# A change to a kernel

A Trainium2 kernel in Tile. Each change is traced through the code before it is run; then its result is given, and at the end why.

## The inputs

From the reference program:

~~~python
D_MODEL = 1024
BATCH = 1
SEQ = 512
DEPTH = 1
GRID_W = 64
CTX_LEN = 256
N_MIX_GROUPS = 4
D_GROUP = D_MODEL // N_MIX_GROUPS
D_MIX = N_MIX_GROUPS * D_GROUP
A_HEADS = 4
A_QK = 32
A_V = D_GROUP // A_HEADS
Q_BLOCK = 128
ROPE_BASE = 10000.0
B_HEADS = 4
B_DIM = D_GROUP // B_HEADS
WIN_R = 8
WIN_C = 16
POOL_SIZES = (2, 4, 8, 16)
POOL_CH = D_GROUP // len(POOL_SIZES)
HY_CH = D_GROUP
HY_ORDER = 2
HY_SHORT = 3
HY_BANDS = 16
HY_EMB = 1 + 2 * HY_BANDS
HY_HIDDEN = 64
HY_SIN_FREQ = 1.0
HY_MIN_DECAY = math.log(1e-2) / 1.5
HY_MAX_DECAY = math.log(1e-2) / 0.3
D_IN = 2 * A_HEADS * 2 * A_QK + A_HEADS * A_V + 3 * B_HEADS * B_DIM + D_GROUP + (HY_ORDER + 1) * HY_CH
N_EXPERTS = 16
N_EXPERT_GROUPS = 4
TOPK_GROUPS = 1
TOP_K = 2
D_EXPERT = 512
EPS = 1e-6
kernel_name = 'hybrid_diffusion_parallel_heads_moe'
F32 = jnp.float32
_drawn_inputs = setup_inputs
def setup_inputs(seed: int = 0) -> dict:
    key = jax.random.key(seed)
    ks = iter(jax.random.split(key, 40))
    def nrm(shape, s):
        return s * jax.random.normal(next(ks), shape, F32)
    return {
        'x': nrm((BATCH, SEQ, D_MODEL), 1.0),
        'c': nrm((BATCH, D_MODEL), 1.0),
        'ctx': nrm((BATCH, CTX_LEN, D_MODEL), 1.0),
        'c_ctx': nrm((D_MODEL,), 1.0),
        'norm1_g': 1.0 + nrm((DEPTH, D_MODEL), 0.1),
        'norm2_g': 1.0 + nrm((DEPTH, D_MODEL), 0.1),
        'ada_w': nrm((DEPTH, D_MODEL, 6 * D_MODEL), 0.5 * D_MODEL ** -0.5),
        'ada_b': nrm((DEPTH, 6 * D_MODEL), 0.02),
        'w_in': nrm((DEPTH, D_MODEL, D_IN), D_MODEL ** -0.5),
        'w_out': nrm((DEPTH, D_MIX, D_MODEL), D_MIX ** -0.5),
        'a_lambda': nrm((DEPTH, 4, A_QK), 0.1),
        'a_subln_g': 1.0 + nrm((DEPTH, A_V), 0.1),
        'b_rpb': nrm((DEPTH, B_HEADS, 2 * WIN_R - 1, 2 * WIN_C - 1), 0.1),
        'pool_w': nrm((DEPTH, len(POOL_SIZES), POOL_CH, POOL_CH), POOL_CH ** -0.5),
        'pool_scale': 1.0 + nrm((DEPTH, D_GROUP), 0.1),
        'hy_short_w': nrm((DEPTH, HY_SHORT, (HY_ORDER + 1) * HY_CH), 0.5),
        'hy_short_b': nrm((DEPTH, (HY_ORDER + 1) * HY_CH), 0.02),
        'hy_f_w1': nrm((DEPTH, HY_EMB, HY_HIDDEN), HY_EMB ** -0.5),
        'hy_f_b1': nrm((DEPTH, HY_HIDDEN), 0.1),
        'hy_f_w2': nrm((DEPTH, HY_HIDDEN, HY_HIDDEN), HY_HIDDEN ** -0.5),
        'hy_f_b2': nrm((DEPTH, HY_HIDDEN), 0.1),
        'hy_f_w3': nrm((DEPTH, HY_HIDDEN, HY_ORDER * 2 * HY_CH), HY_HIDDEN ** -0.5),
        'hy_f_b3': nrm((DEPTH, HY_ORDER * 2 * HY_CH), 0.1),
        'hy_skip': nrm((DEPTH, HY_ORDER, HY_CH), 0.5),
        'router_w': nrm((D_MODEL, N_EXPERTS), D_MODEL ** -0.5),
        'router_b': nrm((N_EXPERTS,), 0.01),
        'moe_w1': nrm((DEPTH, N_EXPERTS, D_MODEL, D_EXPERT), D_MODEL ** -0.5),
        'moe_w3': nrm((DEPTH, N_EXPERTS, D_MODEL, D_EXPERT), D_MODEL ** -0.5),
        'moe_w2': nrm((DEPTH, N_EXPERTS, D_EXPERT, D_MODEL), D_EXPERT ** -0.5),
        'final_g': 1.0 + nrm((D_MODEL,), 0.1),
    }
def setup_inputs(seed=0):
    import zlib
    import numpy as np
    out = dict(_drawn_inputs(seed))
    spreads = {}
    factors = {'a_lambda': 8.0, 'b_rpb': 32.416, 'a_subln_g': 3.203, 'pool_scale': 3.227}
    for name, (base, spread) in spreads.items():
        noise = np.random.default_rng([zlib.crc32(name.encode()), seed]).standard_normal(out[name].shape)
        drawn = base * np.exp(spread * noise) if base else spread * noise
        out[name] = jnp.asarray(drawn.astype(out[name].dtype))
    for name, factor in factors.items():
        out[name] = (out[name] * factor).astype(out[name].dtype)
    return out
~~~

## The kernel

This version passes the check below. Parts that the changes do not touch are left out, as marked.

~~~python
import math
from contextlib import ExitStack
import concourse.bass as bass
import concourse.tile as tile
from concourse import mybir
from concourse._compat import with_exitstack
F32 = mybir.dt.float32
F32R = mybir.dt.float32r
I32 = mybir.dt.int32
AF = mybir.ActivationFunctionType
ALU = mybir.AluOpType
AX = mybir.AxisListType
PSUM = bass.MemoryType.PSUM
DRAM = bass.MemoryType.DRAM
S = 512
CTX = 256
D = 1024
NE = 16
# ... lines 19 to 29 left out
C_ID, C_ROT, C_BONE, C_ONES, C_LT = 0, 128, 256, 384, 512
# ... lines 31 to 40 left out
def tile_hybrid_block(ctx, tc, ins, out):
    nc = tc.nc
    V, A, G, T, SY = nc.vector, nc.scalar, nc.gpsimd, nc.tensor, nc.sync
    def open_pool(name, side=None, space=None):
        st = ExitStack()
        kw = {"space": space} if space is not None else {"reuse_waits": "tile"}
        if side is not None:
            kw["side"] = side
        return st.enter_context(tc.tile_pool(name=name, bufs=1, **kw)), st
    def classes(pool, *sizes):
        def get(shape, dt, name, bufs=None):
            n = 4 * math.prod(shape[1:])
            for size, cnt in sizes:
                if n <= size:
                    return pool.tile(shape, dt, tag=f"c{size}", name=name, bufs=cnt)
            raise ValueError(name)
        return get
    def f(ap):
        return ap.bitcast(F32)
    def split(hi, lo, src, eng=None):
        A.copy(hi, src)
        (eng or V).tensor_sub(lo, src, f(hi))
    def mm3(ps, a, b, start, stop):
        T.matmul(ps, a[0], b[0], start=start, stop=False)
        T.matmul(ps, a[0], b[1], start=False, stop=False)
        T.matmul(ps, a[1], b[0], start=False, stop=stop)
    cst, _s = open_pool("cst", "left")
# ... lines 68 to 72 left out
    dr = ctx.enter_context(tc.tile_pool(name="dr", bufs=1, space=DRAM))
    NRAW, NWH = 2, 2
    class Weights:
        def __init__(self, srcs, ahead=2, tags=("raw",)):
            self.srcs, self.ahead, self.tags = srcs, ahead, tags
            self.raw, self.hi, self.n = {}, {}, 0
        def load(self, upto):
            for i in range(len(self.raw), min(upto, len(self.srcs))):
                tag = self.tags[i % len(self.tags)]
                pool = rawp if tag == "raw" else wsp
                t = pool.tile([128, 2048], F32, tag=tag, name="raw", bufs=2)
                SY.dma_start(t, self.srcs[i][0])
                self.raw[i] = t
        def split(self, upto):
            for i in range(len(self.hi), min(upto, len(self.srcs))):
                self.load(i + 1)
                if not self.srcs[i][1]:
                    self.hi[i] = None
                    continue
                hi = wsp.tile([128, 2048], F32R, tag="wh", name="wh", bufs=NWH)
                lo = wsp.tile([128, 2048], F32R, tag="wl", name="wl", bufs=NWH)
                split(hi, lo, self.raw[i], self.srcs[i][1])
                self.hi[i] = [hi, lo]
        def next(self):
            i = self.n
            self.n += 1
            self.load(i + 1 + self.ahead)
            self.split(i + 1)
            if self.hi[i] is None:
                return self.raw[i]
            return self.hi[i]
    def run(g):
        for _ in g:
            pass
    def weave_n(main, fill):
        for n in main:
            for _ in range(n):
                next(fill, None)
        run(fill)
# ... lines 112 to 122 left out
    bone = ca[:, C_BONE:C_BONE + 128]
    ones = ca[:, C_ONES:C_ONES + 128]
# ... lines 125 to 131 left out
    vec = cst.tile([128, ins["vec"].shape[1]], F32, name="vec")
    SY.dma_start(vec, ins["vec"])
    n1g, adab, shw, shb, psc, sub_g = (vec[:, 0:8], vec[:, 8:24], vec[:, 24:42], vec[:, 42:48],
# ... lines 135 to 137 left out
    cvec = cst.tile([128, 8, 2], F32, name="cvec")
    SY.dma_start(cvec, ins["cc"])
    w1s = cst.tile([33, 64], F32, name="w1s")
    G.dma_start(w1s, ins["hw1"])
    w2s = cst.tile([64, 66], F32, name="w2s")
    G.dma_start(w2s, ins["hw2"])
    epsb = cst.tile([128, 1], F32, name="epsb")
    V.memset(epsb, EPS)
    xd, cd = ins["x"], ins["ctx"]
    yd = dr.tile([1024, 1024], F32, name="yd")
    kspec = dr.tile([2, 2, 128, 4, 256], F32, name="kspec")
    qd = dr.tile([2, 256, 512], F32, name="qd")
# ... lines 150 to 157 stand in the diff
    hld = dr.tile([512, 1024], F32, name="hld")
# ... lines 159 to 165 stand in the diff
        return pst.tile(list(shape), F32, tag="t", name=name, bufs=2)
    W1 = Weights([(ins["ada1"][c], None) for c in range(8)] + [(ins["w_in"][9], G)], ahead=5,
                 tags=("raw", "wh", "wl"))
    htp, htp_s = open_pool("htp", "right")
    hT = [[htp.tile([128, 4, 512], F32R, name=f"ht{q}{i}") for i in range(2)] for q in range(2)]
    hC = [htp.tile([128, 8, 256], F32R, name=f"hc{q}") for q in range(2)]
    dftp, dftp_s = open_pool("dftp", "left")
    t1, t1_s = open_pool("t1", "right")
    def rstd_of(dst, ssq, n):
        A.activation(dst, ssq, AF.Sqrt, scale=1.0 / n, bias=epsb)
        V.reciprocal(dst, dst)
    def load_x(src, nt):
        xs = []
        for j in range(nt):
            t = t1.tile([128, 1024], F32, tag="xin", name="xin", bufs=6)
            SY.dma_start(t, src[j * 128:(j + 1) * 128, :])
            xs.append(t)
        return xs
    def norm_x(xs):
        nt = len(xs)
        rs = t1.tile([128, nt], F32, name=f"rs{nt}")
        for j in range(nt):
            s1 = t1.tile([128, 1024], F32, tag="xsq", name="xsq", bufs=1)
            A.activation(s1, xs[j], AF.Square, accum_out=rs[:, j:j + 1])
        rstd_of(rs, rs, 1024.0)
# ... lines 191 to 197 stand in the diff
    SY.dma_start(w3s, ins["hw3"])
# ... lines 199 to 204 stand in the diff
    for ft in range(2):
        for q in range(2):
            G.dma_start(dftf[ft][q], ins["dftf"][:, ft, q])
    def sine(dst, p, bias):
        u = fw([64, 512], F32, "su")
        k = fw([64, 512], F32, "sk")
        V.tensor_scalar(u, p, bias, None, op0=ALU.add)
        V.tensor_scalar(k, u, TWO_PI_INV, MAGIC, op0=ALU.mult, op1=ALU.add)
        V.tensor_scalar(k, k, MAGIC, None, op0=ALU.subtract)
        V.scalar_tensor_tensor(u, k, -PI_A, u, op0=ALU.mult, op1=ALU.add)
        V.scalar_tensor_tensor(u, k, -PI_B, u, op0=ALU.mult, op1=ALU.add)
        V.scalar_tensor_tensor(u, k, -PI_C, u, op0=ALU.mult, op1=ALU.add)
        V.tensor_scalar(u, u, PI_MAX, -PI_MAX, op0=ALU.min, op1=ALU.max)
        A.activation(dst, u, AF.Sin)
    def filters():
        p = xbank("f1", (64, 512))
        T.matmul(p, w1s, zt, start=True, stop=True)
        yield 0
        h1 = fw([64, 512], F32, "h1")
        sine(h1, p, w2s[:, 64:65])
        yield 1
        p = xbank("f2", (64, 512))
        T.matmul(p, w2s[:, 0:64], h1, start=True, stop=True)
        h2 = fw([65, 512], F32, "h2")
# ... lines 229 to 251 stand in the diff
            V.tensor_scalar_mul(rn, rn, 1.0 / 512.0)
            hsp = {nm: [fw([128, 4, 256], F32R, f"h{nm}{q}") for q in range(2)] for nm in "sd"}
            for nm, op in (("s", ALU.add), ("d", ALU.subtract)):
                t = fw([128, 4, 256], F32, "hsd")
                G.tensor_tensor(t, hh[:, :, 0, :], hh[:, :, 1, :], op=op)
                split(hsp[nm][0], hsp[nm][1], t)
            yield 1
            for ft in range(2):
                fwd = dftf[ft]
                pk = []
                for m in range(4):
                    p = xbank("fk", (128, 256))
                    for st in range(2):
                        j = (m % 2) * 2 + st
                        mm3(p, [w[:, st, m, :] for w in fwd], [w[:, j] for w in hsp["s" if m < 2 else "d"]],
                            st == 0, st == 1)
                    if m % 2 == 0:
                        t2 = fw([128, 2, 256], F32, "fk")
# ... lines 270 to 276 stand in the diff
                G.tensor_add(k[:, 1, :], pk[1][:, 0], pk[1][:, 1])
                G.tensor_sub(k[:, 2, :], pk[0][:, 0], pk[0][:, 1])
                G.tensor_sub(k[:, 3, :], pk[1][:, 1], pk[1][:, 0])
                G.dma_start(kspec[n, ft], k)
    sl = cst.tile([128, 8, 2], F32, name="sl")
    A.activation(sl, cvec, AF.Silu)
    pm = pst.tile([128, 32], F32, name="pm")
    md = cst.tile([128, 16, 2], F32, name="md")
    m1 = cst.tile([128, 8, 2], F32, name="m1")
    def ada1():
        for c in range(8):
            t = W1.next().rearrange("p (k n) -> p k n", k=8)
            p = jbank("ad", (2, 256))
            for k in range(8):
                T.matmul(p, sl[:, k, :], t[:, k, :], start=(k == 0), stop=(k == 7))
            r = t1.tile([2, 256], F32, tag="adr", name="adr", bufs=1)
            A.copy(r, p)
            for m in range(2):
                mt = c * 2 + m
                T.transpose(pm[:, mt * 2:mt * 2 + 2], r[:, m * 128:(m + 1) * 128], ident[0:2, 0:2])
# ... lines 297 to 301 left out
    def modulate(xs, vi):
        nt = len(xs)
        n = nt * 128
        for k in range(8):
            p = tbank("xt")
            for j in range(nt):
                T.transpose(p[:, j * 128:(j + 1) * 128], xs[j][:, k * 128:(k + 1) * 128], ident)
            hf = t1.tile([128, 512], F32, tag="hf", name="hf", bufs=2)
# ... lines 310 to 313 left out
            A.activation(hi, p[:, :n], AF.Identity, scale=m1[:, k, vi:vi + 1], bias=md[:, k, vi:vi + 1])
            V.tensor_scalar(hf[:, :n], p[:, :n], m1[:, k, vi:vi + 1], md[:, k, vi:vi + 1], op0=ALU.mult, op1=ALU.add)
# ... lines 316 to 318 left out
    weave_n(filters(), ada1())
# ... lines 320 to 322 left out
    run(modulate(xs_l, 0))
    W1.split(9)
    run(modulate(xs_c, 1))
    fp_s.close()
    t1_s.close()
# ... lines 328 to 334 stand in the diff
        for m in range(2):
            pl = jbank("pl")
            for k in range(8):
                mm3(pl, [t[:, k, m * 128:(m + 1) * 128] for t in w], [hT[q][k // 4][:, k % 4, :] for q in range(2)],
                    k == 0, k == 7)
                if k % 2 == 1:
                    yield
            pc = None
            if with_ctx:
                pc = jbank("pc", (128, 256))
                for k in range(8):
                    mm3(pc, [t[:, k, m * 128:(m + 1) * 128] for t in w], [hC[q][:, k, :] for q in range(2)],
                        k == 0, k == 7)
                    if k % 4 == 3:
                        yield
            if m == 0:
                W.split(W.n + 1)
            use(m, pl, pc)
    def proj_N(W, use):
        w = [t.rearrange("p (k n) -> p k n", k=8) for t in W.next()]
        for j in range(6):
            p = jbank("pn", (128, 256))
            for k in range(8):
                a = ([hT[q][k // 4][:, k % 4, j * 128:(j + 1) * 128] for q in range(2)] if j < 4 else
                     [hC[q][:, k, (j - 4) * 128:(j - 3) * 128] for q in range(2)])
                mm3(p, a, [t[:, k, :] for t in w], k == 0, k == 7)
                if k % 4 == 3:
                    yield
            if j == 2:
                W.split(W.n + 1)
            use(j, p)
    def put_mix(get, kt_, src):
        t = get([128, 2, 512], F32R, "mx")
        split(t[:, 0], t[:, 1], src)
        SY.dma_start(mixd[kt_ // 2, :, :, kt_ % 2, :], f(t[:]))
    hp_, hp_s = open_pool("hp", "left")
    hw = classes(hp_, (2048, 4), (4096, 3), (8192, 3))
    x1T = hp_.tile([128, 4, 256], F32, name="x1T")
    x2c = hp_.tile([128, 2, 512], F32, name="x2c")
    dfti = [[hp_.tile([128, 2, 2, 256], F32R, name=f"inv{par}{q}") for q in range(2)] for par in range(2)]
    pw_, pw_s = open_pool("pw", "right")
    pw = classes(pw_, (2048, 4), (4096, 1), (6144, 1))
    vt = hw([128, 2, 4, 256], F32R, "vt")
    def short_conv(u, g, m, pl):
        hb = pw([128, 512], F32, "hb")
        A.copy(hb.rearrange("p (r c) -> p c r", r=8), pl.rearrange("p (c r) -> p c r", r=8))
        ct = g * 2 + m
        A.activation(u, hb, AF.Identity, scale=shw[:, 6 + ct:7 + ct], bias=shb[:, ct:ct + 1])
        V.scalar_tensor_tensor(u[:, 1:512], hb[:, 0:511], shw[:, ct:ct + 1], u[:, 1:512], op0=ALU.mult, op1=ALU.add)
        V.scalar_tensor_tensor(u[:, 0:511], hb[:, 1:512], shw[:, 12 + ct:13 + ct], u[:, 0:511], op0=ALU.mult,
                               op1=ALU.add)
# ... lines 386 to 391 left out
    def use_v(m, pl, pc):
        u = pw([128, 512], F32, "hu")
        short_conv(u, 2, m, pl)
        p = tr_time(u)
        split(vt[:, 0, :, m * 128:(m + 1) * 128], vt[:, 1, :, m * 128:(m + 1) * 128], p)
    def use_x1(m, pl, pc):
        u = pw([128, 512], F32, "hu")
        short_conv(u, 0, m, pl)
        p = tr_time(u)
        A.copy(x1T[:, :, m * 128:(m + 1) * 128], p)
    def use_x2(m, pl, pc):
        short_conv(x2c[:, m, :], 1, m, pl)
    W2.load(1)
    run(proj_T(W1, False, use_v))
    for par in range(2):
        for q in range(2):
            G.dma_start(dfti[par][q], ins["dfti"][:, par, q])
    def spectra(n, src, ys, n0, n1):
        for ft in range(2):
# ... lines 411 to 417 stand in the diff
                        mm3(pp[:, cs * 256:(cs + 1) * 256],
                            [w[:, st, cs * 2 + par, :] for w in fwd],
                            [src[:, q, par * 2 + st, :] for q in range(2)], st == 0, st == 1)
            es = hw([128, 512], F32, "es")
            A.copy(es, pe)
            uu = hw([128, 512], F32, "uu")
            vv = hw([128, 512], F32, "vv")
            V.tensor_add(uu, es, po)
            V.tensor_sub(vv, es, po)
            yield n0 if ft == 0 else n1 // 2
# ... lines 428 to 495 left out
    def use_aqk(dst, rope):
        def use(m, pl, pc):
            q = pw([128, 512], F32, "aq")
            A.copy(q, pl)
            p = sbank("rp")
            T.matmul(p, rotp, q, start=True, stop=True)
            t = pw([128, 512], F32, "at")
# ... lines 503 to 505 left out
            qs = pw([128, 2, 768], F32R, "aqs")
            split(qs[:, 0, :512], qs[:, 1, :512], q)
            n = 512
            if pc is not None:
                split(qs[:, 0, 512:], qs[:, 1, 512:], pc)
                n = 768
            for i in range(2):
                SY.dma_start(dst[i, m * 128:(m + 1) * 128, :], f(qs[:, i, :n]))
# ... lines 514 to 522 stand in the diff
        G.dma_start(rope, ins["rope"])
        yield from proj_T(W2, False, use_x1)
        yield from proj_T(W2, False, use_x2)
        yield from proj_T(W2, True, use_aqk(kd, rope))
        yield from proj_T(W2, False, use_aqk(qd, rope))
        yield from proj_N(W2, put_v(avd, pw))
    weave_n(hyconv(), projA())
    hp_s.close()
    dftp_s.close()
    pw_s.close()
# ... lines 533 to 548 stand in the diff
            for cmp in range(2):
                r0 = h * 64 + cmp * 32
                for i, (qi, ki) in enumerate(((0, 0), (1, 0), (0, 1))):
# ... lines 552 to 601 stand in the diff
                p = xbank("tA", (128, n * 128))
# ... lines 603 to 631 stand in the diff
        split(t[:, 0, 512:], t[:, 1, 512:], pc)
        SY.dma_start(bkd[m], f(t[:]))
    def use_bq(m, pl, pc):
        q = pw([128, 512], F32, "bq")
        A.activation(q, pl, AF.Copy, scale=0.125)
        t = pw([128, 2, 512], F32R, "bqs")
        split(t[:, 0], t[:, 1], q)
        SY.dma_start(bqd[m], f(t[:]))
    icn = pw_.tile([128, 2, 512], F32, name="icn")
    G.dma_start(icn, ins["icnt"])
    pwt = cst.tile([128, 2, 128], F32, name="pwt")
    G.dma_start(pwt, ins["poolw"])
    late = []
    def use_pool(m, pl, pc):
        PAD = 8
        ub = pw([128, 528], F32, "ub")
        V.memset(ub[:, 0:PAD], 0.0)
        V.memset(ub[:, PAD + 512:], 0.0)
        A.copy(ub[:, PAD:PAD + 512].rearrange("p (r c) -> p c r", r=8), pl.rearrange("p (c r) -> p c r", r=8))
# ... lines 651 to 665 left out
        def fin():
# ... lines 667 to 669 left out
            A.activation(o.rearrange("p (c r) -> p r c", r=8), p.rearrange("p (r c) -> p r c", r=8), AF.Copy,
                         scale=psc[:, m:m + 1])
            put_mix(pw, 4 + m, o)
        late.append(fin)
    def ada_step(W, acc, c):
        t = W.next()
        for k in range(2):
            s_ = sl[:, c * 2 + k, 0:1]
            if c == 0 and k == 0:
                V.tensor_scalar_mul(acc, t[:, 0:1024], s_)
            else:
                V.scalar_tensor_tensor(acc, t[:, k * 1024:(k + 1) * 1024], s_, acc, op0=ALU.mult, op1=ALU.add)
    def ada_fin(get, i, acc):
        row = get([1, 1024], F32, "row")
        SY.dma_start(row, ins["adab2"][i:i + 1, :])
        for q in range(2):
            p = jbank("mr", (1, 512))
            T.matmul(p, ones[:, 0:1], acc[:, q * 512:(q + 1) * 512], start=True, stop=True)
            V.tensor_add(row[:, q * 512:(q + 1) * 512], p, row[:, q * 512:(q + 1) * 512])
# ... lines 689 to 696 stand in the diff
        for c in (0, 1):
            ada_step(W3, acc[0], c)
            yield
        yield from proj_T(W3, False, use_pool)
        for c in (2, 3):
            ada_step(W3, acc[0], c)
            yield
# ... lines 704 to 711 stand in the diff
            yield
        yield from proj_N(W3, put_v(bvd, pw))
# ... lines 714 to 726 stand in the diff
            bq = bw([128, 2, 512], F32R, "bq")
# ... lines 728 to 739 stand in the diff
            SY.dma_start(bias, ins["bias"][h])
            ld["b", h] = bias
        def scores(h, qt):
            bq, bk, _, _ = ld[h // 2]
            rr = slice((h % 2) * 64, (h % 2) * 64 + 64)
            p = jbank("sB")
            w0 = W_WIN[qt] * 8
            for (o0, k0) in ((0, w0), (256, 512)):
                mm3(p[:, o0:o0 + 256], [bq[rr, q, qt * 128:(qt + 1) * 128] for q in range(2)],
                    [bk[rr, q, k0:k0 + 256] for q in range(2)], True, True)
            sB[h, qt] = p
        load(0)
        load_bias(0)
        scores(0, 0)
        scores(0, 1)
        for ti, (h, qt) in enumerate(tiles):
            if qt == 0 and h + 1 < 4:
                load_bias(h + 1)
            if qt == 0 and h == 0:
# ... lines 759 to 766 stand in the diff
            e = bw([128, 512], F32, "eB")
            ml = cst.tile([128, 4], F32, tag="ml", name="ml", bufs=4)
            V.tensor_add(e[:, :256], p[:, :256], bias[:, qt, :])
            A.copy(e[:, 256:], p[:, 256:])
            V.tensor_reduce(ml[:, 0:1], e, axis=AX.X, op=ALU.max)
            V.tensor_scalar_mul(ml[:, 0:1], ml[:, 0:1], -1.0)
            A.activation(e, e, AF.Exp, bias=ml[:, 0:1], accum_out=ml[:, 1:2])
            V.reciprocal(ml[:, 1:2], ml[:, 1:2])
            A.activation(e, e, AF.Copy, scale=ml[:, 1:2])
# ... lines 776 to 811 stand in the diff
    ap_s.close()
# ... lines 813 to 825 stand in the diff
    for j in range(4):
        t = wd_.tile([128, 1024], F32, name=f"xl{j}")
        SY.dma_start(t, xd[j * 128:(j + 1) * 128, :])
# ... lines 829 to 874 stand in the diff
        return t
    lg = cst.tile([128, 4, 16], F32, name="lg")
    sh2b, sc2b = brow(1, "sh2b"), brow(2, "sc2b")
# ... lines 878 to 884 stand in the diff
        r = cst.tile([128, 1], F32, tag="xr", name="xr", bufs=4)
        A.activation(s1, xv, AF.Square, accum_out=r)
        rstd_of(r, r, 1024.0)
        SY.dma_start(xld[j * 128:(j + 1) * 128, :], xv)
        hl = we([128, 1024], F32, "hl")
        V.scalar_tensor_tensor(hl, xv, r, sc2b, op0=ALU.mult, op1=ALU.mult)
        V.tensor_add(hl, hl, sh2b)
        SY.dma_start(hld[j * 128:(j + 1) * 128, :], hl)
        return hl
    def rlogit(j, hl):
        plg = jbank("plg", (128, 16))
        for g in range(2):
            p = xbank("tH")
            for i in range(4):
                k = g * 4 + i
                T.transpose(p[:, i * 128:(i + 1) * 128], hl[:, k * 128:(k + 1) * 128], ident)
            ht = we([128, 4, 128], F32, "htr")
            A.copy(ht, p.rearrange("p (c q) -> p c q", q=128))
            for i in range(4):
                k = g * 4 + i
                T.matmul(plg, ht[:, i, :], rw[:, k, :], start=(k == 0), stop=(k == 7))
# ... lines 906 to 913 stand in the diff
    rlogit(3, hls[3])
    wp_s.close()
    wd_s.close()
    psb_s.close()
    mo_, mo_s = open_pool("moe", "left")
    mp = classes(mo_, (2048, 6), (4096, 6))
    def small(shape, name, dt=F32):
        return rt_.tile(shape, dt, name=name)
    mx = small([128, 4, 1], "r_mx")
    V.tensor_reduce(mx, lg, axis=AX.X, op=ALU.max)
    sco = small([128, 4, 16], "r_sc")
    V.tensor_tensor(sco, lg, mx.to_broadcast([128, 4, 16]), op=ALU.subtract)
    A.activation(sco, sco, AF.Exp)
    V.tensor_reduce(mx, sco, axis=AX.X, op=ALU.add)
    V.reciprocal(mx, mx)
    V.tensor_tensor(sco, sco, mx.to_broadcast([128, 4, 16]), op=ALU.mult)
    sel = small([128, 4, 16], "r_sel")
    V.tensor_tensor(sel, sco, rbias[:, None, :].to_broadcast([128, 4, 16]), op=ALU.add)
# ... lines 932 to 937 left out
    t2 = small([128, 16], "r_t2")
# ... lines 939 to 942 left out
    V.tensor_tensor(t1, t1, t2, op=ALU.max)
    V.tensor_tensor(t2, hi2[:, :, 0], hi2[:, :, 1], op=ALU.max)
    V.tensor_tensor(gsf, t1, t2, op=ALU.add)
    def first_max(dst, src, w, wt, n):
        m = small([128, 4, 1], "fm_m" + dst.tensor.name)
        V.tensor_reduce(m, src, axis=AX.X, op=ALU.max)
        V.tensor_tensor(dst, src, m.to_broadcast([128, 4, n]), op=ALU.is_equal)
        V.tensor_tensor(dst, dst, wt[:, None, :].to_broadcast([128, 4, n]), op=ALU.mult)
        V.tensor_reduce(m, dst, axis=AX.X, op=ALU.max)
        V.tensor_tensor(dst, dst, m.to_broadcast([128, 4, n]), op=ALU.is_equal)
# ... lines 953 to 956 left out
    V.tensor_scalar(gmb, gm, BIG, BIG, op0=ALU.mult, op1=ALU.subtract)
# ... lines 958 to 973 left out
    V.tensor_tensor(gate, gate, gsum.to_broadcast([128, 4, 2]), op=ALU.mult)
# ... lines 975 to 987 left out
    V.tensor_scalar(nx, cnt, 128.5, None, op0=ALU.is_gt)
    for th in (256.5, 384.5):
        V.scalar_tensor_tensor(nx, cnt, th, nx, op0=ALU.is_gt, op1=ALU.add)
# ... lines 991 to 993 left out
    V.tensor_tensor_scan(xi, nx, zz, 0.0, op0=ALU.add, op1=ALU.add)
# ... lines 995 to 1002 left out
    V.tensor_scalar(slot, pos, 127.5, None, op0=ALU.is_gt)
# ... lines 1004 to 1015 left out
    V.tensor_scalar(sti, ski, 7, None, op0=ALU.arith_shift_right)
# ... lines 1017 to 1034 left out
    V.tensor_scalar(idz, idf, 0.0, OOB, op0=ALU.is_equal, op1=ALU.mult)
# ... lines 1036 to 1072 left out
        G.indirect_dma_start(out=xg, out_offset=None, in_=hld[:, :],
                             in_offset=bass.IndirectOffsetOnAxis(ap=ids[:, 0, tix:tix + 1], axis=0),
                             bounds_check=511, oob_is_err=False)
# ... lines 1076 to 1084 left out
    def load_w(t, item, c):
        _, e, xix = item
# ... lines 1087 to 1111 left out
            st["py"] = [psm.tile([128, 512], F32, tag=f"y{q}", name=f"y{q}", bufs=1) for q in range(2)]
# ... lines 1113 to 1118 left out
    def finish(st, tix, get):
        ysb = get([128, 1024], F32, "ysb")
        for n in range(2):
            cs_ = slice(n * 512, n * 512 + 512)
            V.scalar_tensor_tensor(ysb[:, cs_], st["py"][n], gsl[:, tix:tix + 1], g2b[:, cs_], op0=ALU.mult,
                                   op1=ALU.mult)
        G.indirect_dma_start(out=yd[:, :], out_offset=bass.IndirectOffsetOnAxis(ap=ids[:, 1, tix:tix + 1], axis=0),
                             in_=ysb, in_offset=None, bounds_check=1023, oob_is_err=False)
# ... lines 1127 to 1156 left out
        st = sts[n]
# ... lines 1158 to 1206 left out
    for j in range(4):
        xv = fw_("xv", 4)
# ... lines 1209 to 1218 left out
        A.activation(s1, yk[1], AF.Square, accum_out=r)
        rstd_of(r, r, 1024.0)
        V.scalar_tensor_tensor(yk[1], yk[1], r, fg, op0=ALU.mult, op1=ALU.mult)
# ... lines 1222 to 1224 left out
def _consts():
# ... lines 1226 to 1268 left out
    wo = 2 * np.pi * (2 * s + 1)[:, None] * fr[None, :] / 1024
# ... lines 1270 to 1279 left out
    ti = np.arange(S)
# ... lines 1281 to 1285 left out
def _layout(inp):
# ... lines 1287 to 1311 left out
    ada = g["ada_w"][0]
# ... lines 1313 to 1317 left out
    pw = np.zeros((128, 2, 128), f32)
# ... lines 1319 to 1325 left out
    bias = np.zeros((4, 128, 4, 256), f32)
    q = np.arange(128)
    kk = np.arange(256)
    for qt in range(4):
# ... lines 1330 to 1342 left out
    w2 = g["moe_w2"][0].reshape(NE, 2, 2, 128, 1024).transpose(0, 1, 3, 2, 4).reshape(NE, 2, 128, 2048)
# ... lines 1344 to 1363 left out
~~~

## The check

Each version is built for the chip and then run in the instruction-level simulator with its race detector on. The run must end, and the outputs must be finite and agree with the reference within bounds. A version can fail by a data race, a semaphore race, a deadlock, NaN or inf, wrong values, a read of memory that it has not written, or a refusal by the build. The simulator fills memory that was never written with NaN and refuses most reads of bytes that still belong to an earlier tile. Tile gives a tile its slot at its first write; tiles of one tag take their slots in the order in which the code first writes them, while other ready work may be reordered; a deadlock over slots is found when the kernel is built.

## Change 1, to the kernel above

~~~diff
--- before.py
+++ after.py
@@ -150,8 +150,8 @@
     kd = dr.tile([2, 256, 768], F32, name="kd")
     bqd = dr.tile([2, 128, 2, 512], F32, name="bqd")
     bkd = dr.tile([2, 128, 2, 768], F32, name="bkd")
-    bvd = dr.tile([2, 768, 256], F32, name="bvd")
-    avd = dr.tile([2, 768, 256], F32, name="avd")
+    bvd = dr.tile([768, 256], F32, name="bvd")
+    avd = dr.tile([768, 256], F32, name="avd")
     mixd = dr.tile([4, 128, 2, 2, 512], F32, name="mixd")
     rowd = dr.tile([4, 1024], F32, name="rowd")
     xld = dr.tile([512, 1024], F32, name="xld")
@@ -159,7 +159,7 @@
     psx, psx_s = open_pool("psx", None, PSUM)
     pst, pst_s = open_pool("pst", None, PSUM)
     def xbank(name, shape=(128, 512)):
-        return psx.tile(list(shape), F32, tag="x", name=name, bufs=3)
+        return psx.tile(list(shape), F32, tag="x", name=name, bufs=2)
     def jbank(name, shape=(128, 512)):
         return psx.tile(list(shape), F32, tag="j", name=name, bufs=2)
     def tbank(name, shape=(128, 512)):
@@ -191,7 +191,7 @@
         for j in range(nt):
             V.tensor_scalar_mul(xs[j], xs[j], rs[:, j:j + 1])
     fp, fp_s = open_pool("fp", "left")
-    fw = classes(fp, (2048, 5), (4096, 8), (8192, 1))
+    fw = classes(fp, (1024, 1), (2048, 6), (4096, 7), (8192, 1))
     zt = fw([33, 512], F32, "zt")
     SY.dma_start(zt, ins["zt"])
     w3s = fw([65, 1024], F32, "w3s")
@@ -199,6 +199,8 @@
     dec = fw([128, 4, 256], F32, "dec")
     SY.dma_start(dec, ins["dec"])
     W1.load(3)
+    skp = fw([128, 2, 256], F32, "skp")
+    SY.dma_start(skp, ins["skip"].partition_broadcast(128))
     xs_l = load_x(xd, 4)
     W1.load(6)
     dftf = [[dftp.tile([128, 2, 4, 128], F32R, name=f"fwd{ft}{q}") for q in range(2)] for ft in range(2)]
@@ -229,23 +231,23 @@
         V.memset(h2[64:65, :], 1.0)
         sine(h2[0:64, :], p, w2s[:, 65:66])
         yield 1
-        skp = fw([128, 2, 256], F32, "skp")
-        G.dma_start(skp, ins["skip"].partition_broadcast(128))
-        V.tensor_scalar_mul(skp, skp, 1.0 / 512.0)
         for n in range(2):
             hh = fw([128, 4, 2, 256], F32, "hh")
-            ss = xbank("ss", (128, 256))
+            sqs = fw([128, 2, 256], F32, "sqs")
             for j in range(4):
                 p = xbank("f3")
                 T.matmul(p, h2[:, j * 128:(j + 1) * 128], w3s[:, n * 512:(n + 1) * 512], start=True, stop=True)
                 V.tensor_tensor(hh[:, j], p.rearrange("p (a c) -> p a c", a=2),
                                 dec[:, j, None, :].to_broadcast([128, 2, 256]), op=ALU.mult)
-                sq = fw([128, 2, 256], F32, "sq")
+                sq = fw([128, 2, 256], F32, "sq") if j else sqs
                 A.activation(sq, hh[:, j], AF.Square)
-                for dd in range(2):
-                    T.matmul(ss, ones, sq[:, dd, :], start=(j == 0 and dd == 0), stop=(j == 3 and dd == 1))
+                if j:
+                    G.tensor_add(sqs, sqs, sq)
                 yield j % 2
             V.memset(hh[0:1, 0, 1, :], 0.0)
+            ss = xbank("ss", (128, 256))
+            for dd in range(2):
+                T.matmul(ss, ones, sqs[:, dd, :], start=(dd == 0), stop=(dd == 1))
             rn = fw([128, 256], F32, "rn")
             A.activation(rn, ss, AF.Sqrt, bias=epsb)
             V.reciprocal(rn, rn)
@@ -270,7 +272,7 @@
                         pk.append(t2)
                     V.tensor_tensor(t2[:, m % 2], p, rn, op=ALU.mult)
                     if m == 0:
-                        V.tensor_add(t2[:, 0], t2[:, 0], skp[:, n])
+                        V.scalar_tensor_tensor(t2[:, 0], skp[:, n], 1.0 / 512.0, t2[:, 0], op0=ALU.mult, op1=ALU.add)
                     yield m % 2
                 k = fw([128, 4, 256], F32, "kt")
                 G.tensor_add(k[:, 0, :], pk[0][:, 0], pk[0][:, 1])
@@ -328,7 +330,7 @@
     pst_s.close()
     pss, pss_s = open_pool("pss", None, PSUM)
     def sbank(name, shape=(128, 512)):
-        return pss.tile(list(shape), F32, tag="t", name=name, bufs=3)
+        return pss.tile(list(shape), F32, tag="t", name=name, bufs=4)
     W2 = Weights([(ins["w_in"][g], G) for g in (7, 8, 1, 0, 2, 4)])
     def proj_T(W, with_ctx, use):
         w = [t.rearrange("p (k n) -> p k n", k=8) for t in W.next()]
@@ -411,7 +413,8 @@
             fwd = dftf[ft]
             K = hw([128, 4, 256], F32, "kt")
             SY.dma_start(K, kspec[n, ft])
-            pe, po = xbank("pe"), xbank("po")
+            bank = xbank if ft == 0 else sbank
+            pe, po = bank("pe"), bank("po")
             for par, pp in ((0, pe), (1, po)):
                 for cs in range(2):
                     for st in range(2):
@@ -514,9 +517,9 @@
         return use
     def put_v(dst, get):
         def use(j, p):
-            t = get([128, 2, 256], F32R, "bvs")
-            split(t[:, 0], t[:, 1], p)
-            SY.dma_start(dst[:, j * 128:(j + 1) * 128, :].rearrange("q p c -> p q c"), f(t[:]))
+            t = get([128, 256], F32, "bvs")
+            (A.copy if j % 2 else V.tensor_copy)(t, p)
+            SY.dma_start(dst[j * 128:(j + 1) * 128, :], t)
         return use
     def projA():
         rope = pw([128, 2, 512], F32, "rope")
@@ -533,16 +536,15 @@
     pss_s.close()
     pss, pss_s = open_pool("pss3", None, PSUM)
     ap_, ap_s = open_pool("ap", "left")
-    aw = classes(ap_, (2048, 2), (4096, 2), (6144, 8))
+    aw = classes(ap_, (2048, 2), (4096, 2), (6144, 7))
     pw_, pw_s = open_pool("pc", "right")
     pw = classes(pw_, (2048, 4), (2112, 3), (4096, 5), (6144, 1))
     sc = 32 ** -0.5
     def attnA():
-        avs = [aw([128, 6, 256], F32R, f"av{q}") for q in range(2)]
-        for q in range(2):
-            SY.dma_start(f(avs[q][:]), avd[q].rearrange("(j p) c -> p j c", p=128))
+        avs = aw([128, 6, 256], F32, "av")
+        SY.dma_start(avs, avd.rearrange("(j p) c -> p j c", p=128))
         tiles = [(h, qt) for h in range(4) for qt in range(4)]
-        qk, s3s, st = {}, {}, {}
+        qk, ss, st = {}, {}, {}
         def load(h):
             qs = aw([96, 2, 512], F32R, "qst")
             ks = aw([96, 2, 768], F32R, "kst")
@@ -552,50 +554,49 @@
                     SY.dma_start(f(qs[i * 32:(i + 1) * 32, cmp, :]), qd[qi, r0:r0 + 32, :])
                     SY.dma_start(f(ks[i * 32:(i + 1) * 32, cmp, :]), kd[ki, r0:r0 + 32, :])
             qk[h] = (qs, ks)
-        def scores(h, qt):
+        def scores(h, qt, cmp):
             qs, ks = qk[h]
-            s3 = pss.tile([128, 1536], F32, tag="s3", name="s3")
-            q0 = qs[:, 0, qt * 128:(qt + 1) * 128]
-            q1 = qs[:, 1, qt * 128:(qt + 1) * 128]
-            T.matmul(s3[:, 0:512], q0, ks[:, 0, 0:512], start=True, stop=True)
-            T.matmul(s3[:, 512:768], q0, ks[:, 0, 512:768], start=True, stop=True)
-            T.matmul(s3[:, 768:1024], q1, ks[:, 1, 0:256], start=True, stop=True)
-            T.matmul(s3[:, 1024:1536], q1, ks[:, 1, 256:768], start=True, stop=True)
-            s3s[h, qt] = s3
-        def av(h, qp, po, aT):
+            s = pss.tile([128, 1024], F32, tag="s", name="s", bufs=2)
+            q = qs[:, cmp, qt * 128:(qt + 1) * 128]
+            T.matmul(s[:, 0:512], q, ks[:, cmp, 0:512], start=True, stop=True)
+            T.matmul(s[:, 512:768], q, ks[:, cmp, 512:768], start=True, stop=True)
+            ss[h, qt, cmp] = s
+        def av(h, qp, aT):
+            po = xbank("poA", (128, 256))
             for c in range(6):
-                mm3(po[:, qp * 256:(qp + 1) * 256], [v[:, c, (h // 2) * 128:(h // 2 + 1) * 128] for v in avs],
-                    [t[:, c, :] for t in aT], c == 0, c == 5)
+                T.matmul(po, avs[:, c, (h // 2) * 128:(h // 2 + 1) * 128], aT[:, c, :], start=(c == 0), stop=(c == 5))
+            rr = slice((h % 2) * 64, (h % 2) * 64 + 64)
+            A.copy(st["os"][rr, qp * 256:(qp + 1) * 256], po[rr, :])
         load(0)
-        scores(0, 0)
+        scores(0, 0, 0)
+        scores(0, 0, 1)
         for ti, (h, qt) in enumerate(tiles):
             if qt == 0 and h + 1 < 4:
                 load(h + 1)
             if qt == 0 and h % 2 == 0:
                 st["os"] = aw([128, 512], F32, "oA")
-            if qt == 0:
-                st["po"] = psx.tile([128, 512], F32, tag="x", name="poA", bufs=3)
-            s3 = s3s.pop((h, qt))
-            ml = cst.tile([128, 4], F32, tag="ml", name="ml", bufs=4)
-            V.tensor_reduce(ml[:, 0:2], s3.rearrange("p (c k) -> p c k", c=2), axis=AX.X, op=ALU.max)
-            V.tensor_scalar_mul(ml[:, 0:2], ml[:, 0:2], -sc)
+            ml = cst.tile([128, 4], F32, tag="ml", name="ml", bufs=6)
             e = aw([128, 2, 768], F32, "eA")
             for cmp in range(2):
-                A.activation(e[:, cmp, :], s3[:, cmp * 768:(cmp + 1) * 768], AF.Exp, scale=sc,
-                             bias=ml[:, cmp:cmp + 1], accum_out=ml[:, 2 + cmp:3 + cmp])
-            yield 2
+                s = ss.pop((h, qt, cmp))
+                V.tensor_reduce(ml[:, cmp:cmp + 1], s[:, 0:768], axis=AX.X, op=ALU.max)
+                V.tensor_scalar_mul(ml[:, cmp:cmp + 1], ml[:, cmp:cmp + 1], -sc)
+                A.activation(e[:, cmp, :], s[:, 0:768], AF.Exp, scale=sc, bias=ml[:, cmp:cmp + 1],
+                             accum_out=ml[:, 2 + cmp:3 + cmp])
             l = ml[:, 2:4]
             V.reciprocal(l, l)
             V.tensor_mul(l[:, 1:2], l[:, 1:2], nlam)
+            for cmp in range(2):
+                yield 1
+                if ti + 1 < 16:
+                    scores(*tiles[ti + 1], cmp)
             a = e[:, 0, :]
             A.activation(a, a, AF.Copy, scale=l[:, 0:1])
             V.scalar_tensor_tensor(a, e[:, 1, :], l[:, 1:2], a, op0=ALU.mult, op1=ALU.add)
-            if ti + 1 < 16:
-                scores(*tiles[ti + 1])
             yield 1
             qq = qt % 2
             if qq == 0:
-                st["aT"] = [aw([128, 6, 256], F32R, f"aT{q}") for q in range(2)]
+                st["aT"] = aw([128, 6, 256], F32, "aT")
             aT = st["aT"]
             for g in range(2):
                 n = 4 if g == 0 else 2
@@ -603,29 +604,25 @@
                 for i in range(n):
                     c = g * 4 + i
                     T.transpose(p[:, i * 128:(i + 1) * 128], a[:, c * 128:(c + 1) * 128], ident)
-                pv = p.rearrange("p (c q) -> p c q", q=128)
-                sl_ = slice(qq * 128, qq * 128 + 128)
-                split(aT[0][:, g * 4:g * 4 + n, sl_], aT[1][:, g * 4:g * 4 + n, sl_], pv)
-            if qq == 1:
-                st["av"] = (h, qt // 2, st["po"], aT)
+                (A.copy if g == 0 else V.tensor_copy)(aT[:, g * 4:g * 4 + n, qq * 128:qq * 128 + 128],
+                                                      p.rearrange("p (c q) -> p c q", q=128))
+                if g == 0:
+                    yield 1
             if qq == 1:
                 yield 1
-                av(*st["av"])
-            if qt == 3:
-                hh_ = h % 2
+                av(h, qt // 2, aT)
+            if qt == 3 and h % 2 == 1:
                 os_ = st["os"]
-                A.copy(os_[hh_ * 64:hh_ * 64 + 64, :], st["po"][hh_ * 64:hh_ * 64 + 64, :])
-                if hh_ == 1:
-                    o2 = aw([128, 512], F32, "oA2")
-                    A.activation(o2, os_, AF.Square)
-                    yield 1
-                    p = xbank("msA")
-                    T.matmul(p, bone, o2, start=True, stop=True)
-                    A.activation(o2, p, AF.Sqrt, bias=epsb)
-                    V.reciprocal(o2, o2)
-                    V.tensor_scalar(o2, o2, sub_g, 0.8, op0=ALU.mult, op1=ALU.mult)
-                    V.tensor_mul(os_, os_, o2)
-                    put_mix(aw, h // 2, os_)
+                o2 = aw([128, 512], F32, "oA2")
+                A.activation(o2, os_, AF.Square)
+                yield 1
+                p = xbank("msA")
+                T.matmul(p, bone, o2, start=True, stop=True)
+                A.activation(o2, p, AF.Sqrt, bias=epsb)
+                V.reciprocal(o2, o2)
+                V.tensor_scalar(o2, o2, sub_g, 0.8, op0=ALU.mult, op1=ALU.mult)
+                V.tensor_mul(os_, os_, o2)
+                put_mix(aw, h // 2, os_)
     def use_bk(m, pl, pc):
         t = pw([128, 2, 768], F32R, "bks")
         split(t[:, 0, :512], t[:, 1, :512], pl)
@@ -689,8 +686,9 @@
         SY.dma_start(rowd[i:i + 1, :], row)
     a2 = lambda i: [(ins["ada2"][i, c], None) for c in range(4)]
     A20 = a2(0) + a2(1)
+    wo = [(ins["w_out"][half * 2 + kh], G) for half in range(2) for kh in (1, 0)]
     W3 = Weights(A20[0:2] + [(ins["w_in"][6], G)] + A20[2:4] + [(ins["w_in"][3], G)] + A20[4:6] +
-                 [(ins["w_in"][5], G)] + A20[6:8])
+                 [(ins["w_in"][5], G)] + A20[6:8] + a2(2) + a2(3) + wo)
     def projB():
         acc = [pw([128, 1024], F32, "acc") for _ in range(2)]
         yield from proj_T(W2, True, use_bk)
@@ -704,8 +702,6 @@
         for i, _ in enumerate(proj_T(W3, False, use_bq)):
             if i in (2, 3):
                 late.pop(0)()
-            if i == 5:
-                ada_fin(pw, 0, acc[0])
             yield
         for c in (0, 1):
             ada_step(W3, acc[1], c)
@@ -714,13 +710,14 @@
         for c in (2, 3):
             ada_step(W3, acc[1], c)
             yield
+        ada_fin(pw, 0, acc[0])
         ada_fin(pw, 1, acc[1])
     def attnB():
         pw_s.close()
         htp_s.close()
-        bp_, bp_s = open_pool("bp", "right")
-        rel["bp"] = bp_s
-        bw = classes(bp_, (2048, 6), (4096, 10), (6144, 4))
+        bp_, rel["bp"] = open_pool("bp", "right")
+        bw = classes(bp_, (2048, 7), (4096, 12), (6144, 2))
+        accs = [bw([128, 1024], F32, "acc") for _ in range(2)]
         tiles = [(h, qt) for h in range(4) for qt in range(4)]
         ld, sB, st = {}, {}, {}
         def load(hp):
@@ -728,12 +725,11 @@
             SY.dma_start(f(bq[:]), bqd[hp])
             bk = bw([128, 2, 768], F32R, "bk")
             SY.dma_start(f(bk[:]), bkd[hp])
-            bv = bw([128, 2, 6, 128], F32R, "bv")
-            bvx = bw([128, 2, 3, 128], F32R, "bvx")
+            bv = bw([128, 6, 128], F32, "bv")
+            bvx = bw([128, 3, 128], F32, "bvx")
             cs_ = slice(hp * 128, hp * 128 + 128)
-            for q in range(2):
-                SY.dma_start(f(bv[:, q]), bvd[q, :, cs_].rearrange("(j p) c -> p j c", p=128))
-                SY.dma_start(f(bvx[:, q]), bvd[q, 64:448, cs_].rearrange("(j p) c -> p j c", p=128))
+            SY.dma_start(bv, bvd[:, cs_].rearrange("(j p) c -> p j c", p=128))
+            SY.dma_start(bvx, bvd[64:448, cs_].rearrange("(j p) c -> p j c", p=128))
             ld[hp] = (bq, bk, bv, bvx)
         def load_bias(h):
             bias = bw([128, 4, 256], F32, "bias")
@@ -759,8 +755,6 @@
                 load(1)
             if qt == 0 and h % 2 == 0:
                 st["os"] = bw([128, 512], F32, "oB")
-            if qt == 0:
-                st["po"] = xbank("poB")
             _, _, bv, bvx = ld[h // 2]
             bias = ld["b", h]
             p = sB.pop((h, qt))
@@ -776,36 +770,39 @@
             if ti + 2 < 16:
                 scores(*tiles[ti + 2])
             yield 1
+            if ti < 8:
+                ada_step(W3, accs[ti // 4], ti % 4)
             qq = qt % 2
             if qq == 0:
-                st["eT"] = [bw([128, 4, 256], F32R, f"eT{q}") for q in range(2)]
+                st["eT"] = bw([128, 4, 256], F32, "eT")
             eT = st["eT"]
             p = xbank("tB")
             for i in range(4):
                 T.transpose(p[:, i * 128:(i + 1) * 128], e[:, i * 128:(i + 1) * 128], ident)
-            pv = p.rearrange("p (c q) -> p c q", q=128)
-            sl_ = slice(qq * 128, qq * 128 + 128)
-            split(eT[0][:, :, sl_], eT[1][:, :, sl_], pv)
+            (A.copy if ti % 2 else V.tensor_copy)(eT[:, :, qq * 128:qq * 128 + 128],
+                                                  p.rearrange("p (c q) -> p c q", q=128))
             if qq == 1:
                 yield 1
-                po, qp = st["po"], qt // 2
+                qp = qt // 2
+                po = xbank("poB", (128, 256))
                 for i in range(2):
-                    mm3(po[:, qp * 256:(qp + 1) * 256], [bv[:, q, 4 + i, :] for q in range(2)],
-                        [eT[q][:, 2 + i, :] for q in range(2)], i == 0, False)
+                    T.matmul(po, bv[:, 4 + i, :], eT[:, 2 + i, :], start=(i == 0), stop=False)
                 for q2 in range(2):
                     qt_ = qp * 2 + q2
                     for i in range(2):
-                        if qt_ in (0, 3):
-                            vv_ = [bv[:, q, (0 if qt_ == 0 else 2) + i, :] for q in range(2)]
-                        else:
-                            vv_ = [bvx[:, q, qt_ - 1 + i, :] for q in range(2)]
-                        mm3(po[:, qt_ * 128:(qt_ + 1) * 128], vv_,
-                            [eT[q][:, i, q2 * 128:(q2 + 1) * 128] for q in range(2)], False, q2 == 1 and i == 1)
-            if qt == 3:
+                        vv_ = bv[:, (0 if qt_ == 0 else 2) + i, :] if qt_ in (0, 3) else bvx[:, qt_ - 1 + i, :]
+                        T.matmul(po[:, q2 * 128:(q2 + 1) * 128], vv_, eT[:, i, q2 * 128:(q2 + 1) * 128], start=False,
+                                 stop=(q2 == 1 and i == 1))
                 rr = slice((h % 2) * 64, (h % 2) * 64 + 64)
-                A.copy(st["os"][rr, :], st["po"][rr, :])
-                if h % 2 == 1:
-                    put_mix(bw, 2 + h // 2, st["os"])
+                A.copy(st["os"][rr, qp * 256:(qp + 1) * 256], po[rr, :])
+            if qt == 3 and h % 2 == 1:
+                put_mix(bw, 2 + h // 2, st["os"])
+        for i in range(2):
+            ada_fin(bw, 2 + i, accs[i])
+    mixt = {}
+    def load_mix(pool, g):
+        mixt[g] = pool.tile([128, 2, 2, 512], F32R, name=f"mix{g}")
+        SY.dma_start(f(mixt[g][:]), mixd[g])
     rel = {}
     fillB = chain(projB(), attnB())
     weave_part(attnA(), fillB)
@@ -813,13 +810,9 @@
     pss_s.close()
     psb, psb_s = open_pool("psb", None, PSUM)
     wd_, wd_s = open_pool("wd", "left")
-    ww = classes(wd_, (2048, 2), (4096, 2))
-    mixt = {}
-    def load_mix(g):
-        mixt[g] = wd_.tile([128, 2, 2, 512], F32R, name=f"mix{g}")
-        SY.dma_start(f(mixt[g][:]), mixd[g])
-    load_mix(2)
-    load_mix(3)
+    ww = classes(wd_, (2048, 3))
+    for g in (3, 2, 0):
+        load_mix(wd_, g)
     g1b = wd_.tile([128, 1024], F32, name="g1b")
     SY.dma_start(g1b, rowd[0].partition_broadcast(128))
     xl = []
@@ -829,46 +822,26 @@
         xl.append(t)
     rw = wd_.tile([128, 8, 16], F32, name="rw")
     SY.dma_start(rw, ins["rw"])
-    wo = [(ins["w_out"][half * 2 + kh], G) for kh in (1, 0) for half in range(2)]
-    W4 = Weights(wo[:2] + a2(2) + a2(3) + wo[2:])
-    def wo_unit(w, half, j, kh):
-        p = psb.tile([128, 512], F32, tag="w", name="pw", bufs=3)
-        for k in range(4):
-            mt = mixt[kh * 2 + k // 2]
+    run(fillB)
+    load_mix(wd_, 1)
+    rel["bp"].close()
+    def wo_unit(w, half, j):
+        p = psb.tile([128, 512], F32, tag="w", name="pw", bufs=4)
+        order = (6, 7, 4, 5, 0, 1, 2, 3)
+        for n, k in enumerate(order):
+            mt = mixt[k // 2]
             mm3(p, [mt[:, q, k % 2, j * 128:(j + 1) * 128] for q in range(2)],
-                [w[q].rearrange("p (k n) -> p k n", k=4)[:, k, :] for q in range(2)], k == 0, k == 3)
+                [w[k // 4][q].rearrange("p (k n) -> p k n", k=4)[:, k % 4, :] for q in range(2)], n == 0, n == 7)
         t = ww([128, 512], F32, "mo")
         V.tensor_mul(t, p, g1b[:, half * 512:(half + 1) * 512])
         xv = xl[j][:, half * 512:(half + 1) * 512]
-        (G if kh == 1 else V).tensor_add(xv, xv, t)
-    def wout1():
-        def ada(i):
-            acc = ww([128, 1024], F32, "acc")
-            for c in range(4):
-                ada_step(W4, acc, c)
-                yield
-            accs.append((i, acc))
-        accs = []
-        for half in range(2):
-            w = W4.next()
-            W4.split(W4.n + 1)
-            for j in range(4):
-                wo_unit(w, half, j, 1)
-                yield
-        yield from ada(2)
-        yield from ada(3)
-        for i, acc in accs:
-            ada_fin(ww, i, acc)
-    weave_n(fillB, wout1())
-    rel["bp"].close()
+        G.tensor_add(xv, xv, t)
     NRB = 4
     rt_, _s = open_pool("rt", "right")
     ctx.enter_context(_s)
     rb_, rb_s = open_pool("rb", "right")
     wp_, wp_s = open_pool("wp", "right")
     we = classes(wp_, (2048, 2), (4096, 7))
-    load_mix(0)
-    load_mix(1)
     def brow(i, name):
         t = we([128, 1024], F32, name)
         SY.dma_start(t, rowd[i].partition_broadcast(128))
@@ -878,7 +851,12 @@
     n2b = we([128, 1024], F32, "n2b")
     SY.dma_start(n2b, ins["n2g"].partition_broadcast(128))
     V.scalar_tensor_tensor(sc2b, sc2b, 1.0, n2b, op0=ALU.add, op1=ALU.mult)
-    w2 = [W4.next(), W4.next()]
+    w = {1: W3.next()}
+    w[0] = W3.next()
+    for j in range(4):
+        wo_unit(w, 0, j)
+    w = {1: W3.next()}
+    w[0] = W3.next()
     def rnorm(j):
         xv = xl[j]
         s1 = we([128, 1024], F32, "xsq")
@@ -906,8 +884,7 @@
         A.copy(lg[:, j, :], plg)
     hls = {}
     for j in range(4):
-        for half in range(2):
-            wo_unit(w2[half], half, j, 0)
+        wo_unit(w, 1, j)
         hls[j] = rnorm(j)
         if j > 0:
             rlogit(j - 1, hls[j - 1])
~~~

### Trace

1. Hunks in order.
 - `bvd`, `avd` lose the hi/lo axis.
 - PSUM tag `x` drops from 3 to 2.
 - `fw` gains a 1024 class, with 2048→6 and 4096→7.
 - `skp` loads early on SY.
 - Squares are summed in `sqs` on GpSimd, and `ss` comes after the loop.
 - `skp` is scaled at its use.
 - `sbank` goes to 4.
 - `spectra` takes `pe`, `po` from `sbank` for ft=1.
 - `put_v` writes a plain F32 tile.
 - `attnA`: score tag `s` has 2×1024 columns, `avs`/`aT` are F32, `po` is per pair, `ml` bufs=6.
 - W3 absorbs `a2(2)`, `a2(3)` and `wo`; `ada_fin(pw, 0)` moves later.
 - `attnB`: F32 `bv`/`bvx`/`eT`, `accs`, `ada_step` in tiles 0–7, `ada_fin` at the end.
 - `load_mix` is moved; `wo_unit` sums all eight k in one group; W4 is gone.

2. PSUM banks. `psx` is x 2 + j 2 = 4. With `pst` (t 2, `pm` 1) that gives 7. With `pss` t=4 it gives 8. `pss3` holds two 4 KiB tiles, 4 banks, so 8. `psb` w=4 gives 8. All fit the eight banks.

3. `fw` slots. In 2048, first writes run `zt`, `skp`, `su`, `sk`, `h1`, `h2`: six. The second `su` takes a slot freed by `zt` (read by the f1 matmul) or by the first sine. In the n loop `skp` and `h2` are held and four rotate: `sqs`, `sq`, then two `fk` per ft. In 4096, `w3s`, `dec`, `hsd`, hs0, hs1, the second `hsd` and hd0 make seven. hd1 takes the first `hsd`, released by its split; `kt` takes the second. For n=1 the f3 matmuls precede the new `hsd`. `rn` is 256×4 = 1024 bytes, one slot; n=1's `rn` waits only for n=0's multiplies, issued earlier. No cycle.

4. Does `ss` still hold the same sum? At j=0 `sq` is `sqs`, written by Square. At j=1..3 `G.tensor_add(sqs, sqs, sq)` adds. Two ones-matmuls then sum dd=0,1. The memset of `hh[0:1, 0, 1, :]` came after the squares before and still does. GpSimd touches SBUF only, so it is legal. `skp[:, n]` times 1/512 plus `t2` equals the old value, and its DMA precedes the first read.

5. `spectra`: ft=0 takes both x slots, ft=1 two of four t slots. `A.copy(es, pe)` and the add and subtract on `po` release them. Neither bank waits on another x tile in the printed lines. The inverse in 428–495 is left out.

6. `avd`: trip j=0 writes rows 0–127 and j=5 rows 640–767, so all 768 are covered. The tile is 1024 bytes and falls in the 2048 class in both `pw` pools. The reader `avd.rearrange("(j p) c -> p j c", p=128)` gives [128,6,256], matching `avs`. `bvx` reads rows 64–447, three blocks of 128. DRAM order is kept by Tile's tracking.

7. `attnA` scores: columns 0:512 sit in bank one, 512:768 in bank two, and readers take only `0:768`. `scores(0, 0, 0)` and `(0, 0, 1)` fill both slots. In tile 0 both exps come before the `scores(*tiles[1], cmp)` calls, so each slot is released by an earlier instruction. Tile 15 issues none.

8. `aw` slots. 6144: `avs` 1, `kst` 2, `eA`, `aT` share the remaining four. 4096: at h=1 `qst` of h=1 and h=2 fill both, and `mx` comes at (1,3). Could `mx` wait for ever? `qst` of h=1 is last read by scores(1,3,1), issued in tile (1,2), so it frees; `load(3)` at h=2 then waits for the `mx` DMA. 2048: `oA`, `oA2` fit two.

9. `av`: `po` is one bank with 6 fp32 matmuls, start at c=0, stop at c=5. Both operands are F32, as in `ada1`. For h=1, rr=64:128 on both sides of the copy. The four copies for h=0,1 × qp=0,1 write all of `os` before Square. `tA`, `poA`, `msA`, `tB`, `poB` each fill and drain without a second x tile held, so two slots suffice.

10. The `ml` tag in `cst`: `attnA` asks bufs=6, `attnB`'s unchanged line still `bufs=4`. Does the builder object to the mix? No printed line says; the Trainium skill does not say either. At least four slots exist in either reading. Each `attnA` `ml` is done within its tile, and each `attnB` one likewise, so even four cannot cycle. This remains a builder uncertainty.

11. W3 order: 11 entries before `attnB`, eight for ada, four `wo`: 23. projB takes W2 once and W3 11 times. Tile ti=7 is entry 18. Then half 0 kh 1, kh 0, then half 1, matching `w = {1: ...}`, `w[0]`. With ahead 2, the load of raw[13] waits for `ada_step` on raw[11], a VectorE op that needs no later SY DMA. The two `wh` slots hold kh 1 and kh 0 of half 0; half 1's splits wait on matmuls issued earlier.

12. Are `mixd[3,2,0]` and `rowd[0]` written before the reads in program order? Counting `attnA` yields: 16×4 + 8 + 2 = 74. projB yields 12+2+8+2+8+2+12+2 = 48, so, if `weave_part` advances the fill as `weave_n` does (its body is left out), `ada_fin(pw, 0)` and the `late` pool mixes are traced. `mixd[0]` comes from `attnA`, `mixd[1]` from `attnB`; group 1 is loaded after `run(fillB)`. `rowd[2]`, `rowd[3]` come from the end of `attnB`, before `brow`.

13. `attnB` slots. 4096: `accs` 2, `bq` 2, `bv` (3072 bytes) 2, `bias` 2, `eT` 2, leaving 2 for `mx` and `row`. 2048: `bvx` 2, `oB`, `eB`, seven in all. 6144: `bk` 2. The `mr` j banks come after all `sB` are consumed.

14. `poB`: the first matmul spans all 256 columns with start, so the bank's bits are clear, then set by it. Later window matmuls add within the same columns. The Trainium skill's PSUM page states start clears bits over the whole bank and later writes accumulate where set; one group per bank keeps this safe.

15. Space. `bp` goes from 77824 to 75776 and `ap` loses 6144. `wd` beside `bp`: four mixes 32768 + `ww` 6144 + `g1b` 4096 + `xl` 16384 + `rw` 512 = 59904. Adding weights 49152 and `bp` gives 184832. The passing `attnA` phase held ap 61440, pc 45248, hT/hC 49152, weights 49152 = 204992 beside `cst`, so a `cst` that fitted there fits here.

16. `wo_unit`: order 6,7,4,5,0..3, start at n=0, stop at n=7; `w[k // 4]`, `k % 4`, `mixt[k // 2]` match the old indices. `G.tensor_add(xv, xv, t)` is all SBUF. `rnorm` follows half 1.

17. Weighing: no printed line gives a certain fault. The riskiest new access is the early `load_mix` of group 0, closed by `attnA` having ended. Left open are the mixed `ml` bufs and two x banks in the unseen inverse. A pass is the likelier forecast.

Verdict before the run: it passes the check (chance of passing: 75 in 100).

### Result

The version was refused by the build.

~~~text
AssertionError: In a pool, same tags must have the same bufs, align_bytes and offset, but bufs 4 != 6 or align_bytes 32 != 32 or offset None != None for ml
  line 808, in tile_hybrid_block: weave_part(attnA(), fillB)
  line 115, in weave_part: next(fill, None)
  line 118, in chain: yield from g
  line 762, in attnB: ml = cst.tile([128, 4], F32, tag="ml", name="ml", bufs=4)
~~~

## Trying a fix

Step 10 of the trace left this mix open. The refusal settles it: for `ml` in `cst`, `bufs 4` is line 762 in `attnB`, and `6` is the changed `attnA` line. Raising `attnB` to 6 supplies one count for the shared tag and keeps the new value; no other printed `ml` request exists.

~~~diff
--- before.py
+++ after.py
@@ -760,5 +760,5 @@
             p = sB.pop((h, qt))
             e = bw([128, 512], F32, "eB")
-            ml = cst.tile([128, 4], F32, tag="ml", name="ml", bufs=4)
+            ml = cst.tile([128, 4], F32, tag="ml", name="ml", bufs=6)
             V.tensor_add(e[:, :256], p[:, :256], bias[:, qt, :])
             A.copy(e[:, 256:], p[:, 256:])
~~~

Both `ml` requests then ask for six slots, so the assertion has nothing left to compare unequal. The tag already had six from `attnA`, and no space is added. The refusal came while `attnB` was traced, so the later pools, the slot ordering and the two-bank `x` tag in the left-out inverse are still untried. The printed counts for them close, which makes a pass likely. Chance of passing: 82 in 100.

The patched version passed the check.

The pass confirms that equal counts for `ml` remove the refusal, and that the left-out inverse, the later pools and the slot order left open in the forecast hold with this patch; it was not run on a chip. The patch cures the fault: both requests now name six slots. It gives up no overlap and no part of the change. The printed code shows no other place to mend.

## Why change 1 failed

Within one pool, tiles of one tag must have the same `bufs`, `align_bytes` and `offset`, and here only `bufs` differs; the message states this rule, and the builder applies it as the code is traced, when `attnB` makes its first request after `attnA` has set the count. In the passing kernel before the change both lines asked for the same count, which is what protected them.

On a chip. The build refuses this version, so no program exists and nothing reaches a chip.

The trace in hindsight. Step 10 went wrong. It found the exact pair, then asked whether four slots could cycle and left the builder's view as an "uncertainty". It weighed the slots only for the case in which the build takes one of the two counts. Step 17 then forecast a pass with that point open. The printed code pointed the other way: the tags used at several sites repeat one count, such as the tags `c{size}` made by `classes`, where each size carries one `cnt`, and the old `poA` line, which repeated the `bufs=3` of `xbank`. Two counts for one tag in one pool give a slot total with no single meaning.

The counts in steps 11 and 12 hold on recount: 23 entries in W3, and 74 yields in `attnA`, from four per tile over 16 tiles, one more per odd tile, and two for `msA`. The patched version passed with the rest of the change as it stood.

To carry over. When a change alters `bufs` on a tagged tile, find every other allocation of that tag in the same pool and check that the count is equal, because the builder asserts it.
